# A change to a kernel

A Trainium2 kernel in Tile for eight cores. Each change is traced through the code before it is run; then its result is given, and at the end why.

## The inputs

From the reference program:

~~~python
D_MODEL = 1024
BATCH = 1
SEQ = 128
DEPTH = 2
DEC_BATCH = 1
DEC_SEQ = 1024
PAST_LEN = 128
GRID_W = 64
HEAD_DIM = 64
N_ATT_HEADS = 4
ATT_WIDTH = N_ATT_HEADS * 2 * HEAD_DIM
N_FOURIER_GROUPS = 4
FOURIER_GROUP_DIM = 64
FOURIER_WIDTH = N_FOURIER_GROUPS * FOURIER_GROUP_DIM
N_GMLP_HEADS = 4
GMLP_HEAD_DIM = 64
GMLP_WIDTH = N_GMLP_HEADS * GMLP_HEAD_DIM
CHUNK = 128
MIX_WIDTH = ATT_WIDTH + FOURIER_WIDTH + GMLP_WIDTH
IN_WIDTH = 4 * ATT_WIDTH + 2 * FOURIER_WIDTH + 3 * GMLP_WIDTH
ROPE_THETA = 10000.0
DEEPNORM_ALPHA = (2.0 * DEPTH) ** 0.25
DEEPNORM_BETA = (8.0 * DEPTH) ** -0.25
LN_EPS = 1e-5
RMS_EPS = 1e-5
BLOCK_Q = 128
kernel_name = 'hybrid_diffattn_fnet_gmlp_flow_step'
_drawn_inputs = setup_float32
def setup_float32(seed: int = 0) -> dict:
    key = jax.random.key(0)
    ks = jax.random.split(key, 20)
    f32 = jnp.float32
    def nrm(k, shape, s):
        return jax.random.normal(k, shape, f32) * s
    return {
        'x_prompt': nrm(ks[0], (BATCH, SEQ, D_MODEL), 1.0),
        'x_sample': nrm(ks[1], (DEC_BATCH, DEC_SEQ, D_MODEL), 1.0),
        'c': nrm(ks[2], (DEC_BATCH, D_MODEL), 1.0),
        'cache_k': nrm(ks[3], (DEC_BATCH, DEPTH, N_ATT_HEADS, PAST_LEN, 2 * HEAD_DIM), 1.0),
        'cache_v': nrm(ks[4], (DEC_BATCH, DEPTH, N_ATT_HEADS, PAST_LEN, 2 * HEAD_DIM), 1.0),
        'c_ctx': nrm(ks[5], (D_MODEL,), 1.0),
        'w_ada': nrm(ks[6], (DEPTH, D_MODEL, 3 * D_MODEL), D_MODEL ** -0.5),
        'b_ada': nrm(ks[7], (DEPTH, 3 * D_MODEL), 0.02),
        'w_in': nrm(ks[8], (DEPTH, D_MODEL, IN_WIDTH), D_MODEL ** -0.5),
        'w_out': nrm(ks[9], (DEPTH, MIX_WIDTH, D_MODEL), DEEPNORM_BETA * MIX_WIDTH ** -0.5),
        'lam_q1': nrm(ks[10], (DEPTH, HEAD_DIM), 0.1),
        'lam_k1': nrm(ks[11], (DEPTH, HEAD_DIM), 0.1),
        'lam_q2': nrm(ks[12], (DEPTH, HEAD_DIM), 0.1),
        'lam_k2': nrm(ks[13], (DEPTH, HEAD_DIM), 0.1),
        'subln_w': 1.0 + nrm(ks[14], (DEPTH, 2 * HEAD_DIM), 0.02),
        'fourier_w': nrm(ks[15], (DEPTH, N_FOURIER_GROUPS, FOURIER_GROUP_DIM, FOURIER_GROUP_DIM), FOURIER_GROUP_DIM ** -0.5),
        'gmlp_ws': nrm(ks[16], (DEPTH, N_GMLP_HEADS, CHUNK, CHUNK), CHUNK ** -0.5),
        'gmlp_bs': nrm(ks[17], (DEPTH, N_GMLP_HEADS, CHUNK), 0.02),
        'ln_g': 1.0 + nrm(ks[18], (DEPTH, D_MODEL), 0.02),
        'ln_b': nrm(ks[19], (DEPTH, D_MODEL), 0.02),
    }
def setup_float32(seed=0):
    import zlib
    import numpy as np
    out = dict(_drawn_inputs(seed))
    spreads = {}
    factors = {'cache_k': 6.319,
     'cache_v': 5.984,
     'lam_q1': 8.0,
     'lam_k1': 8.0,
     'lam_q2': 5.034,
     'lam_k2': 4.164,
     'subln_w': 8.0,
     'gmlp_bs': 8.0}
    for name, (base, spread) in spreads.items():
        noise = np.random.default_rng([zlib.crc32(name.encode()), seed]).standard_normal(out[name].shape)
        drawn = base * np.exp(spread * noise) if base else spread * noise
        out[name] = __import__('jax').numpy.asarray(drawn.astype(out[name].dtype))
    for name, factor in factors.items():
        out[name] = (out[name] * factor).astype(out[name].dtype)
    return out
def setup_inputs():
    return {k: jnp.asarray(v).astype(jnp.bfloat16) for k, v in setup_float32(0).items()}
~~~

## The kernel

This version passes the check below. Parts that the changes do not touch are left out, as marked.

~~~python
import math
import numpy as np
import ml_dtypes
import concourse.bass as bass
from concourse import mybir
BF = mybir.dt.bfloat16
F32 = mybir.dt.float32
I32 = mybir.dt.int32
ALU = mybir.AluOpType
ACTF = mybir.ActivationFunctionType
AX = mybir.AxisListType
G8 = [list(range(8))]
SH = ("core_a", "core_b", "hbm")
R = 144
ALPHA = 4.0 ** 0.25
EPS = 1e-5
def input_shard_spec():
    return {
        "x_prompt": (None, SH, None),
        "x_sample": (None, SH, None),
        "w_ada": (None, None, SH),
        "b_ada": (None, SH),
    }
def _consts():
    bf = ml_dtypes.bfloat16
    common = np.zeros((128, 512), np.float64)
    common[:, 0:128] = np.eye(128)
    k = np.arange(128)
    common[k, 128 + (k ^ 16)] = 1.0
    c = np.arange(64)
    ang = 2 * np.pi * ((c[:, None] * c[None, :]) % 64) / 64
    for g in range(2):
        common[g * 64:(g + 1) * 64, 256 + g * 64:256 + (g + 1) * 64] = np.cos(ang) / 8
        common[g * 64:(g + 1) * 64, 384 + g * 64:384 + (g + 1) * 64] = np.sin(ang) / 8
    per = np.zeros((8, 128, 288 + 2048), np.float64)
    inv = 10000.0 ** (-np.arange(16) / 16)
    p = np.arange(128)
    for r in range(8):
        n = r * 128 + np.arange(128)
        d = p % 64
        pos = np.where((d < 32)[:, None], (n // 64)[None, :], (n % 64)[None, :]).astype(np.float64)
        a = pos * inv[d % 16][:, None]
        sign = np.where((d % 32) < 16, -1.0, 1.0)[:, None]
        per[r, :, 0:128] = np.cos(a)
        per[r, :, 128:256] = np.sin(a) * sign
        nc_ = r * 16 + np.arange(16)
        ac = 2 * np.pi * ((p[:, None] * nc_[None, :]) % 128) / 128
        per[r, :, 256:272] = np.cos(ac) / math.sqrt(128)
        per[r, :, 272:288] = -np.sin(ac) / math.sqrt(128)
        for j in range(8):
            l = j * 128 + p
            al = 2 * np.pi * ((l[:, None] * n[None, :]) % 1024) / 1024
            per[r, :, 288 + j * 256:288 + j * 256 + 128] = np.cos(al) / 32
            per[r, :, 288 + j * 256 + 128:288 + (j + 1) * 256] = -np.sin(al) / 32
    return common.astype(bf), per.astype(bf)
def op(bank=None, after=(), since=None, cols=None, **alts):
    if "P" in alts and cols is None:
        cols = alts["P"] * 2400.0
    return bank, after, since, alts, cols
class Streams:
    LAT = 0.17
    TICK = 3.4133
    GROUPS = {"S0": ("S00", "S01", "S02"), "S1": ("S10", "S11", "S12")}
    def __init__(self, make):
        self.make = make
        self.reset()
    def reset(self, phase=0.0, prio={}):
        self.t = dict.fromkeys("PAVG", 0.0)
        self.ev = {}
        self.streams = []
        self.cur = 0.0
        self.owner = {}
        self.prio = prio
        self.phase = phase
        self.cols = {-1: 3100.0, -2: 3100.0}
        self.bank = dict.fromkeys(("z0", "z1") + self.GROUPS["S0"] + self.GROUPS["S1"], 0.0)
    def speed(self, t):
        k = int((t + self.phase) // self.TICK)
        if self.cols.get(k - 1, 0.0) < 3100.0:
            return 0.5
        return 0.8125 if self.cols.get(k - 2, 0.0) >= 3100.0 else 1.0
    def count(self, b, d, n):
        k = int((b + self.phase) // self.TICK)
        while n > 0:
            f = min(1.0, ((k + 1) * self.TICK - self.phase - b) / d) if d > 0 else 1.0
            self.cols[k] = self.cols.get(k, 0.0) + n * f
            n -= n * f
            d -= (k + 1) * self.TICK - self.phase - b
            b = (k + 1) * self.TICK - self.phase
            k += 1
            if d <= 1e-9:
                break
    def spawn(self, gen, name):
        r = next(gen, None)
        if r is not None:
            self.streams.append([gen, self.prio.get(name, 0.0), self.cur, r, name])
    def done(self, name):
        self.ev[name] = self.cur
    def free(self, tile):
        for k in self.owner.pop(id(tile))[0]:
            self.bank[k] = self.cur
    def start(self, ready, after, since):
        ts = [self.ev.get(a) if not isinstance(a, float) else a for a in after]
        return None if None in ts else max([ready if since is None else since] + ts)
    def find(self, kind, t0):
        if kind == "S":
            c = [(max(self.bank[k] for k in ks), ks) for ks in self.GROUPS.values() if all(self.bank[k] is not None for k in ks)]
            return min(c, default=None)
        c = [(max(self.bank[k], t0), (k,)) for k in ("z0", "z1") if self.bank[k] is not None]
        want = [self.start(r[2], r[3][1], r[3][2]) for r in self.streams if r[3][0] == "S"]
        if all(w is None or w > t0 + 2.5 for w in want):
            c += [(max(t, t0), (k,)) for k, t in self.bank.items() if k[0] == "S" and t is not None]
        return min(c, default=None)
    def run(self):
        while self.streams:
            best = None
            for i, (g, prio, ready, (kind, after, since, alts, cols), name) in enumerate(self.streams):
# ... lines 118 to 126 left out
                for e, d in alts.items():
                    b = max(t0, self.t[e])
                    key = (b + prio + (d if len(alts) > 1 else 0.0), prio, i)
                    if best is None or key < best[0]:
                        best = (key, i, e, b, d, ks)
# ... lines 132 to 140 left out
            self.cur = end
            st[2] = end if since is None else max(st[2], end)
            r = e
            if ks:
                r = self.make(ks[0][:2] if len(ks) == 3 else ks[0])
                for k in ks:
                    self.bank[k] = None
# ... lines 148 to 152 left out
def kernel(tc, ins, outs):
    nc = tc.nc
    V, S, T, P, Y = nc.vector, nc.scalar, nc.tensor, nc.gpsimd, nc.sync
# ... lines 156 to 158 left out
    with tc.sbuf_pool(name="w", bufs=1) as W, tc.sbuf_pool(name="a", bufs=1) as A, \
            tc.sbuf_pool(name="t", bufs=1) as B, tc.psum_pool(name="ps", bufs=2) as PS:
        pz = [PS.tile([128, 512], F32, tag="z%d" % i, name="z%d" % i, bufs=1) for i in range(2)]
        pS = [PS.tile([128, 1536], F32, tag="S%d" % i, name="S%d" % i, bufs=1) for i in range(2)]
        turn = [0, 0]
        def bank(tag):
            k = int(tag[1])
            if tag[0] == "z":
                return pz[k][:]
            return pS[k][:] if len(tag) == 2 else pS[k][:, 512 * int(tag[2]):512 * int(tag[2]) + 512]
        def shaped(a, shape, dt=F32):
            n = math.prod(shape[1:])
            a = (a if dt == F32 else a.bitcast(dt))[0:shape[0], 0:n]
            if len(shape) == 3:
                return a.rearrange("p (a b) -> p a b", a=shape[1])
            if len(shape) == 4:
                return a.rearrange("p (a b c) -> p a b c", a=shape[1], b=shape[2])
            return a
        def zt(shape=None, dt=F32):
            turn[0] ^= 1
            return shaped(bank("z%d" % turn[0]), shape or [128, 512], dt)
        def st():
            turn[1] ^= 1
            return bank("S%d" % turn[1])
        Q = Streams(bank)
        ET = mybir.EngineType
        with tc.manual_schedule(engines={ET.PE, ET.Activation, ET.DVE, ET.SP}):
            DEPTH = 3
            chain = []
            def dep(a, b, why):
                tc.add_manual_dep(a.ins, b.ins.name, mybir.DependencyInfo(mybir.DependencyClass.Sync, mybir.DependencyReason.DATA), reason=why)
            def ld(out, in_, after=None):
                i = Y.dma_start(out=out, in_=in_)
                if len(chain) >= DEPTH:
                    dep(i, chain[-DEPTH], "bounded load queue")
                if after is not None:
                    dep(i, after, "load order")
                chain.append(i)
            vr = A.tile([22, 128], BF, name="vr")
# ... lines 198 to 201 left out
            com = W.tile([128, 512], BF, name="com")
            Y.dma_start(out=com[:], in_=d_common[:, :])
            wada = [W.tile([128, 8, 384], BF, name=f"wada{l}", tag="wada") for l in range(2)]
            def load_wada(l, raw=False):
                (Y.dma_start if raw else ld)(out=wada[l][:], in_=ins["w_ada"][l].rearrange("(k p) c -> p k c", p=128))
            xr = B.tile([128, 1024], BF, name="xr", tag="xr", bufs=2)
            xc0 = A.tile([16, 1024], BF, name="xc0")
            Y.dma_start(out=xc0[:], in_=ins["x_prompt"][0])
            Y.dma_start(out=xr[:], in_=ins["x_sample"][0])
            load_wada(0, True)
            win = [{}, {}]
            def load_win(l, name, c0, n, after=None):
                if name in "kvqg" and len(name) == 1:
                    pair = "kv" if name in "kv" else "qg"
                    if pair not in win[l]:
                        win[l][pair] = W.tile([128, 8, 1024], BF, name=f"w{pair}{l}", tag=f"w{pair}")
                    o = 512 * pair.index(name)
                    t = win[l][pair][:, :, o:o + 512]
                else:
                    t = W.tile([128, 8, n], BF, name=f"w{name}{l}", tag=f"w{name}")[:]
# ... lines 222 to 225 left out
            def load_wout(l):
                t = W.tile([128, 8, 1024], BF, name=f"wout{l}", tag="wout")
                src = ins["w_out"][l].rearrange("(k p) c -> p k c", p=128)
                for k in (4, 6, 0, 2):
                    ld(t[:, k:k + 2, :], src[:, k:k + 2, :])
                win[l]["out"] = t
            load_win(0, "k", 512, 512)
            pid = Y.partition_id()
            per = W.tile([128, 288 + 2048], BF, name="per")
            per_src = d_per[bass.ds(pid, 1), :, :].rearrange("a p c -> (a p) c")
            ident = com[:, 0:128]
            perm = com[:, 128:256]
            cosT = per[:, 0:128]
            sinT = per[:, 128:256]
            onesk = W.tile([128, 128], BF, name="onesk")
            V.memset(onesk[:], 1.0 / 1024)
            ones1 = W.tile([128, 128], BF, name="ones1")
            V.memset(ones1[:], 1.0)
            epsT = W.tile([128, 1], F32, name="epsT")
            V.memset(epsT[:], EPS)
            def warm(n):
                z = zt()
                for _ in range(n):
                    T.matmul(z[:], onesk[:], wz[:], start=True, stop=True)
            wz = W.tile([128, 512], BF, name="wz")
            V.memset(wz[:], 0.0)
            warm(8)
            def rsqrt(out, v, eps):
                S.activation(out, v, ACTF.Ln, bias=eps)
                S.activation(out, out, ACTF.Exp, scale=-0.5)
            def rstd_rows(src, name):
                p = src.shape[0]
                bs = B.tile([p, 2, 6], F32, tag=name + "_b", name=name + "b")
                for i in range(2):
                    V.bn_stats(bs[:, i, :], src[:, 512 * i:512 * i + 512])
                mv = B.tile([p, 2], F32, tag=name + "_m", name=name + "m")
                V.bn_aggr(mv[:], bs[:].rearrange("p a b -> p (a b)"))
                rs = B.tile([p, 1], F32, tag=name + "_r", name=name + "_r")
                rsqrt(rs[:], mv[:, 1:2], epsT[0:p, 0:1])
                return mv[:, 0:1], rs[:, 0:1]
            def norm_rows(src, st=None):
                m, rs = st or rstd_rows(src, "ln" + str(src.shape[0]))
                n = B.tile([src.shape[0], 1024], BF, tag="nrm" + str(src.shape[0]), name="nrm")
                V.tensor_scalar(n[:], src, m, rs, ALU.subtract, ALU.mult)
                return n
            def bl(t, n):
                return t.unsqueeze(2).to_broadcast([t.shape[0], t.shape[1], n])
            def bm(t, n):
                return t.unsqueeze(1).to_broadcast([t.shape[0], n, t.shape[1]])
            def norm_cols(src, out):
                sq = B.tile([128, 8, 16], BF, tag="csq", name="csq")
                hi = B.tile([128, 8, 16], BF, tag="chi", name="chi")
# ... lines 278 to 285 left out
                m = B.tile([128, 2, 16], F32, tag="cm", name="cm")
                S.copy(m[:], ps[:])
                yield
                v_ = B.tile([128, 16], F32, tag="cv_", name="cv_")
                P.tensor_tensor(v_[:], m[:, 0, :], m[:, 0, :], ALU.mult)
                P.tensor_tensor(v_[:], m[:, 1, :], v_[:], ALU.subtract)
                rs = B.tile([128, 16], F32, tag="crs", name="crs")
                rsqrt(rs[:], v_[:], epsT[:, 0:1])
                yield
                t = B.tile([128, 8, 16], F32, tag="ct", name="ct")
# ... lines 296 to 301 left out
            cT = A.tile([128, 22], F32, name="cT")
            V.tensor_copy(cT[:], cT_ps[:])
            ce = A.tile([128, 16], F32, name="ce")
            S.activation(ce[:], cT[:, 0:16], ACTF.Exp, scale=-1.0)
            st128 = rstd_rows(xr[:], "ln128")
            V.tensor_scalar(ce[:], ce[:], 1e30, 1.0, ALU.min, ALU.add)
            V.reciprocal(ce[:], ce[:])
            sc = A.tile([128, 2, 8], BF, name="sc")
            V.tensor_mul(sc[:].rearrange("p a b -> p (a b)"), cT[:, 0:16], ce[:])
            def mod_mine(l):
                mp = zt([128, 3, 2])
                for t in range(3):
                    for k in range(8):
                        T.matmul(mp[:, t, :], wada[l][:, k, t * 128:(t + 1) * 128], sc[:, :, k], start=(k == 0), stop=(k == 7))
                mm = A.tile([128, 3, 2], F32, name=f"mm{l}")
                return mm, V.tensor_add(mm[:], mp[:], cT[:, 16 + 3 * l:19 + 3 * l].unsqueeze(2).to_broadcast([128, 3, 2]))
            def gather(dst, src, stream, pattern="R p f -> S p R f"):
                with tc.collective(replica_groups=G8, shared_outs=[dst], sems=1, stream=stream) as cc:
                    (recv,) = cc.sems
                    cc.remote_dma_broadcast_einops(dst, src, remote_sem=recv, repeat=pattern)
                    cc.wait_inc(recv, 16, acquire=[dst])
            modg = [A.tile([128, 8, 6], F32, name=f"modg{l}") for l in range(2)]
            n16 = norm_rows(xc0[:], st16)
            nrm = norm_rows(xr[:], st128)
            m0, m0i = mod_mine(0)
            gather(modg[0][:], m0[:].rearrange("p a b -> p (a b)"), "m")
            xcp = zt([128, 8, 16], BF)
            for k in range(8):
                T.transpose(xcp[:, k, :], xc0[:, k * 128:(k + 1) * 128], ident[0:16, 0:16])
            xc = B.tile([128, 8, 16], F32, tag="xc", name="xc", bufs=2)
            S.copy(xc[:], xcp[:])
            xcn_ = zt([128, 8, 16], BF)
            for k in range(8):
                T.transpose(xcn_[:, k, :], n16[:, k * 128:(k + 1) * 128], ident[0:16, 0:16])
            nc0 = B.tile([128, 8, 16], F32, tag="ct", name="ct")
            V.tensor_copy(nc0[:], xcn_[:])
            warm(6)
            ld(per[:, 0:288], per_src[:, 0:288], m0i)
            load_win(0, "v", 1024, 512, after=m0i)
            load_win(0, "q", 0, 512)
            v2 = A.tile([34, 128], BF, name="v2")
            P.dma_start(out=v2[0:16, :], in_=ins["ln_g"][:, :].rearrange("l (a b) -> (l a) b", b=128))
            P.dma_start(out=v2[16:32, :], in_=ins["ln_b"][:, :].rearrange("l (a b) -> (l a) b", b=128))
            P.dma_start(out=v2[32:34, :], in_=ins["subln_w"][:, :])
            lamt = A.tile([2, 4, 64], BF, name="lamt")
            for i, n in enumerate(["lam_q1", "lam_k1", "lam_q2", "lam_k2"]):
                P.dma_start(out=lamt[:, i, :], in_=ins[n][:, :])
            ck = A.tile([128, 2, 4, 128], BF, name="ck")
            cv = W.tile([128, 2, 4, 128], BF, name="cv")
            gw = A.tile([128, 2, 4, 128], BF, name="gw")
            wf = A.tile([128, 2, 2, 128], BF, name="wf")
            V.memset(wf[:], 0.0)
            bsT = W.tile([128, 2, 2, R], BF, name="bsT")
            bsf = A.tile([128, 2, 2, 128], BF, name="bsf")
            def load_cache(l):
                ld(out=ck[:, l], in_=ins["cache_k"][0, l].rearrange("h k d -> k h d"))
                ld(out=cv[:, l], in_=ins["cache_v"][0, l].rearrange("h k d -> k h d"))
            load_cache(0)
            def load_small(l):
                ld(out=gw[:, l], in_=ins["gmlp_ws"][l].rearrange("h p q -> p h q"))
                for half in range(2):
                    ld(
                        out=wf[half * 64:half * 64 + 64, l, :, half * 64:half * 64 + 64],
                        in_=ins["fourier_w"][l].rearrange("(p h) m e -> h m p e", h=2)[half])
                    ld(
                        out=bsf[half * 64:half * 64 + 64, l, :, :],
                        in_=ins["gmlp_bs"][l].rearrange("(p h) q -> h p q", h=2)[half].unsqueeze(0).to_broadcast([64, 2, 128]))
            def load_lnp(l):
                g_ = W.tile([128, 1024], BF, name=f"gR{l}", tag="gR")
                b_ = W.tile([128, 1024], BF, name=f"bR{l}", tag="bR")
                ld(out=g_[:], in_=ins["ln_g"][l:l + 1, :].to_broadcast([128, 1024]))
                ld(out=b_[:], in_=ins["ln_b"][l:l + 1, :].to_broadcast([128, 1024]))
                return g_, b_
            RL = (("f", 2048), ("m", 2816), ("gf", 2304), ("u", 2560), ("gm", 3072))
            def params_phases():
                v2p = zt([128, 34], BF)
                T.transpose(v2p[:], v2[:], ident[0:34, 0:34])
                V.tensor_copy(v2T[:], v2p[:])
                ones2 = A.tile([2, 128], F32, name="ones2")
                V.memset(ones2[:], 1.0)
                lp = A.tile([2, 2, 64], F32, name="lp")
                V.tensor_mul(lp[:], lamt[:, 0::2, :], lamt[:, 1::2, :])
                ls = A.tile([2, 2], F32, name="ls")
                V.reduce_sum(ls[:], lp[:], axis=AX.X)
                S.activation(ls[:], ls[:], ACTF.Exp)
                yield
                nl = A.tile([2, 1], F32, name="nl")
                V.tensor_sub(nl[:], ls[:, 1:2], ls[:, 0:1])
                i2 = A.tile([2, 2], F32, name="i2")
                V.tensor_scalar_mul(i2[:], ident[0:2, 0:2], nl[:, 0:1])
                yield
                nlp = zt([128, 2])
                T.matmul(nlp[:], ones2[:], i2[:], start=True, stop=True)
                for l in range(2):
                    V.tensor_scalar_add(nlam[:, l:l + 1], nlp[:, l:l + 1], -lam_init[l])
                    V.tensor_scalar_mul(idL[:, l, :], ident, nlam[:, l:l + 1])
                    V.tensor_scalar_mul(subs[:, l:l + 1], v2T[:, 32 + l:33 + l], (1.0 - lam_init[l]) * math.sqrt(128.0))
            v2T = A.tile([128, 34], F32, name="v2T")
            nlam = W.tile([128, 2], F32, name="nlam")
            subs = W.tile([128, 2], F32, name="subs")
            lam_init = [0.8 - 0.6 * math.exp(-0.3 * l) for l in range(2)]
            ckT = W.tile([128, 2, 4, 128], BF, name="ckT")
            wsT = W.tile([128, 2, 4, 128], BF, name="wsT")
            wsTo = W.tile([128, 2, 4, 16], BF, name="wsTo")
            cw = W.tile([128, 2, 2, 2, 128], BF, name="cw")
            pidp = S.partition_id()
            TIMES = [dict(kall=0., vall=1.5, fall=9.5, per=11., small=15.3, wout=21.5, wada1=26., ck1=32., wgf=0., wu=0., wgm=4.5, wg=8.2),
                     dict(kall=0., vall=3., fall=6.5, per=0., small=0., wout=0., wgf=0., wu=0., wgm=0., wg=0.)]
            PRIO = [dict(context=-2.41, context_kv=-2.04, flip0=-2.57, flip1=-2.36, flip2=-2.39, flip3=-2.17, fourier=-2.39, gate0=-2.39, gate2=-1.75, gate4=-2.36, gate6=-2.06, gateNone=-2.58, gate_row=-2.39, gmlp=-2.39, keep_warm=0.25, params_b=-2.39, prep_keys=-1.56, prep_next=0.0, scores0=-2.75, scores1=-2.39, scores2=-2.39, scores3=-2.1, split_rows=-2.39, tail=-2.31, values0=-2.34, values1=-2.39, values2=-2.39, values3=-2.39),
                    dict(context=-0.48, context_kv=-0.41, flip0=-1.15, flip1=-0.48, flip2=-1.18, flip3=-0.39, fourier=-0.48, gate0=-0.23, gate2=-0.48, gate4=-0.48, gate6=-0.48, gateNone=0.0, gate_row=-0.34, gmlp=-0.48, keep_warm=0.6, params_b=-0.81, scores0=-0.62, scores1=-0.48, scores2=-0.48, scores3=-0.48, split_rows=-0.49, tail=-0.47, values0=-0.48, values1=-0.6, values2=-0.48, values3=-0.63)]
            def trans4(src, dst, copy=None):
                pp = zt([128, 4, 128], BF)
                for h in range(4):
                    T.transpose(pp[:, h, :], src[:, h, :], ident)
                (copy or V.tensor_copy)(dst, pp[:])
            qcp = W.tile([128, 4, 32], BF, name="qcp")
            V.memset(qcp[:], 0.0)
            idL = W.tile([128, 2, 128], BF, name="idL")
            qp = W.tile([128, 2, 4, 128], BF, name="qp")
            V.memset(qp[:], 0.0)
            for l in range(2):
                w = win[l]
                lat = l == 1
                mg = modg[l][:].rearrange("p r (j m) -> p (r j) m", m=2)
                s1 = B.tile([128, 8, 2], F32, tag="s1", name="s1")
                V.tensor_scalar_add(s1[:], mg[:, 8:16, :], 1.0)
                hT = B.tile([128, 8, R], BF, tag="hT", name="hT")
                V.tensor_mul(nc0[:], nc0[:], bl(s1[:, :, 1], 16))
                V.tensor_add(hT[:, :, 128:R], nc0[:], bl(mg[:, 0:8, 1], 16))
                npb = [zt([128, 4, 128], BF) for _ in range(2)]
                for k in range(8):
                    T.transpose(npb[k % 2][:, k // 2, :], nrm[:, k * 128:(k + 1) * 128], ident)
                for k in range(8):
                    src = npb[k % 2][:, k // 2, :]
                    if k % 2 == 0:
                        V.tensor_scalar(hT[:, k, 0:128], src, s1[:, k, 0:1], mg[:, k, 0:1], ALU.mult, ALU.add)
                    else:
                        S.activation(hT[:, k, 0:128], src, ACTF.Identity, bias=mg[:, k, 0:1], scale=s1[:, k, 0:1])
                def proj(ps_ap, wt, col):
                    for k in range(8):
                        T.matmul(ps_ap, wt[:, k, col:col + 128], hT[:, k, :], start=(k == 0), stop=(k == 7))
                def rowproj(ps_ap, wt, c0, n):
                    for k in range(8):
                        T.matmul(ps_ap, hT[:, k, 0:128], wt[:, k, c0:c0 + n], start=(k == 0), stop=(k == 7))
                def ctxproj(ps_ap, wt, col):
                    for k in range(8):
                        T.matmul(ps_ap, wt[:, k, col:col + 128], hT[:, k, 128:R], start=(k == 0), stop=(k == 7))
                def two(s, i):
                    return s[:, 512 * i:512 * i + 288].rearrange("p (a b) -> p a b", a=2)
                pk = B.tile([128, 576], BF, tag="pk", name="pk")
                pp = params_phases() if l == 0 else iter(())
                s = st()
                for h in range(4):
                    proj(two(s, h // 2)[:, h % 2, :], w["k"], h * 128)
                ksb = B.tile([128, 4, R], BF, tag="ksb", name="ksb")
                t1 = B.tile([128, 4, 128], BF, tag="rk1", name="rk1")
                t2 = B.tile([128, 4, 128], BF, tag="rk2", name="rk2")
                for i in range(2):
                    S.copy(ksb[:, 2 * i:2 * i + 2, :], two(s, i))
                sw = [zt([128, 2, 128]) for _ in range(2)]
                for i in range(2):
                    sl = slice(2 * i, 2 * i + 2)
                    T.matmul(sw[i][:], perm, ksb[:, sl, 0:128], start=True, stop=True)
                    V.tensor_mul(t1[:, sl], ksb[:, sl, 0:128], bm(cosT, 2))
                    V.tensor_mul(t2[:, sl], sw[i][:], bm(sinT, 2))
                    V.tensor_add(pk[:, 256 * i:256 * i + 256].rearrange("p (a b) -> p a b", a=2), t1[:, sl], t2[:, sl])
                S.copy(pk[:, 512:576].rearrange("p (a b) -> p a b", a=4), ksb[:, :, 128:R])
                kall = W.tile([128, 8, 576], BF, name="kall", tag="kall")
                gather(kall[:], pk[:], "k")
                if l == 0:
                    pass
                next(pp, None)
                pv = B.tile([128, 576], BF, tag="pv", name="pv")
                s = st()
                rowproj(s[:, 0:512], w["v"], 0, 512)
                for t in range(4):
                    ctxproj(s[:, 512 + 16 * t:528 + 16 * t], w["v"], t * 128)
                S.copy(pv[:, 0:512], s[:, 0:512])
                V.tensor_copy(pv[:, 512:576], s[:, 512:576])
                vall = W.tile([128, 8, 576], BF, name="vall", tag="vall")
                gather(vall[:], pv[:], "v")
                next(pp, None)
                s = st()
                for h in range(4):
                    proj(two(s, h // 2)[:, h % 2, :], w["q"], h * 128)
                qsb = B.tile([128, 4, R], BF, tag="qsb", name="qsb")
                q1 = B.tile([128, 4, 128], F32, tag="rq1", name="rq1")
                q2 = B.tile([128, 4, 128], F32, tag="rq2", name="rq2")
                for i in range(2):
                    S.activation(qsb[:, 2 * i:2 * i + 2, :], two(s, i), ACTF.Copy, scale=0.125)
                sw = [zt([128, 2, 128]) for _ in range(2)]
                for i in range(2):
                    sl = slice(2 * i, 2 * i + 2)
# ... lines 495 to 520 left out
                pf = B.tile([128, 320], BF, tag="pf", name="pf")
                vm = B.tile([128, 8, 64], BF, tag="vm", name="vm")
# ... lines 523 to 525 left out
                for t in range(4):
                    wt = w["f"] if t < 2 else w["m"]
                    ctxproj(s[:, 1024 + 16 * t:1040 + 16 * t], wt, (t % 2) * 128)
                S.copy(pf[:, 0:256], s[:, 0:256])
                V.tensor_copy(pf[:, 256:320], s[:, 1024:1088])
                S.copy(vm[:, 0:4, :].rearrange("p a b -> p (a b)"), s[:, 512:768])
                fall = W.tile([128, 8, 320], BF, name="fall", tag="fall")
                gather(fall[:], pf[:], "f")
                sg = B.tile([128, 8, R], BF, tag="sg", name="sg")
                uT = B.tile([128, 2, R], BF, tag="uT", name="uT")
                mT = B.tile([128, 8, R], BF, tag="mT", name="mT")
                gB = B.tile([128, 1024], BF, tag="gB", name="gB")
                CP = {"A": S.copy, "V": V.tensor_copy, "G": P.tensor_copy}
                EG = {"V": V, "G": P}
                Q.reset((.5, 0.)[l], PRIO[l])
                def gates(*jobs):
                    for name, wt, c0, a, tag in jobs:
# ... lines 543 to 553 left out
                        zs = B.tile([128, 2, R], F32, tag={"a": "zsa", "b": "zsb", "c": "ksb", "d": "pk"}[tag], name="zs")
# ... lines 555 to 557 left out
                        e = B.tile([128, 2, R], F32, tag={"a": "tha", "b": "thb", "c": "qsb", "d": "pv"}[tag], name="th")
# ... lines 559 to 567 left out
                def scores(h, m):
# ... lines 569 to 573 left out
                    ng = B.tile([128, 1], F32, tag="ls_g", name="ng", bufs=8)
                    V.tensor_reduce(ng[:], s[:, 0:1152], axis=AX.X, op=ALU.max, negate=True)
                    yield op(A=1.2, after=[("aT", 0, j0) for j0 in (0, 5) if h == 3])
                    pe = B.tile([128, 1152], BF, tag="ls_p%d%d" % (h % 3, m), name="pe")
                    sm = B.tile([128, 1], F32, tag="ls_m", name="sm", bufs=8)
# ... lines 579 to 582 left out
                def flip(h, aT, j0, n):
                    tp = yield op("z", P=.055 * n)
                    tb = tp.bitcast(BF)
                    for j in range(n):
                        T.transpose(tb[:, 128 * j:128 * j + 128], probs[h, 1][0][:, (j0 + j) * 128:(j0 + j + 1) * 128], ident)
                    e = yield op(A=.055 + .106 * n, V=.065 + .067 * n)
                    CP[e](aT[:, j0:j0 + n, :], tb[:, 0:128 * n].rearrange("p (a b) -> p a b", a=n))
                    Q.free(tp)
                    Q.done(("aT", h, j0))
                def weights(s0, s1_, tag, bufs):
                    yield op(V=.08)
                    r1 = B.tile([128, 1], F32, tag=tag + "_r", name="r1", bufs=bufs)
                    V.reciprocal(r1[:], s1_[:])
                    yield op(V=.22)
                    d = B.tile([128, 128], BF, tag=tag + "_d", name="d1", bufs=bufs)
                    V.tensor_scalar(d[:], idL[:, l, :], s0[:, 0:1], r1[:, 0:1], ALU.mult, ALU.mult)
                    return d
                def rms(o_ps, s0, tag, bufs):
                    e_ = B.tile([128, 1], F32, tag=tag + "_e", name="e_", bufs=bufs)
                    P.tensor_scalar(e_[:], s0[:], s0[:, 0:1], 128.0 * EPS, ALU.mult, ALU.mult)
                    yield op(A=.26)
                    junk = B.tile([128, 128], BF, tag=tag + "_j", name="junk", bufs=2)
                    ss = B.tile([128, 1], F32, tag=tag + "_s", name="ss", bufs=bufs)
                    S.activation(junk[:], o_ps, ACTF.Square, accum_out=ss[:])
                    yield op(A=.19)
                    S.activation(ss[:], ss[:], ACTF.Ln, bias=e_[:, 0:1])
                    yield op(A=.10)
                    S.activation(ss[:], ss[:], ACTF.Exp, scale=-0.5)
                    return ss
                def values(h):
# ... lines 613 to 624 left out
                    aT = B.tile([128, 9, 128], BF, tag="aT%d" % (h % 2), name="aT")
# ... lines 626 to 629 left out
                    for j in range(9):
                        rhs = vall[:, j, 128 * h:128 * h + 128] if j < 8 else cv[:, l, h, :]
                        T.matmul(o, aT[:, j, :], rhs, start=(j == 0), stop=(j == 8))
                    Q.done(("av", h))
                    rs = yield from rms(o, s0, "lr", 4)
                    yield op(V=.2)
                    osb = B.tile([128, 128], BF, tag="osb", name="osb", bufs=4)
# ... lines 637 to 645 left out
                kcf = B.tile([128, 4, 8, 16], BF, tag="kcf", name="kcf")
                zcf = B.tile([128, 4, 8, 16], BF, tag="zcf", name="zcf")
                vc = B.tile([128, 512], BF, tag="vc", name="vc")
                kc = B.tile([128, 4, 128], BF, tag="kc", name="kc")
                def tr4(src, dst):
                    z_ = yield op("z", P=.3)
                    z = shaped(z_, [128, 4, 128], BF)
                    for t in range(4):
                        T.transpose(z[:, t, :], src[:, t].rearrange("p r i -> p (r i)") if len(src.shape) == 4 else src[:, t], ident)
                    e = yield op(A=.48, V=.35)
                    CP[e](dst, z)
                    Q.free(z_)
                def norm_cols(src, out):
                    t0 = Q.cur
                    yield op(A=.16)
                    hi = B.tile([128, 8, 16], BF, tag="chi", name="chi")
                    S.copy(hi[:], src)
                    yield op(since=t0, G=.38)
                    sq = B.tile([128, 8, 16], BF, tag="csq", name="csq")
# ... lines 665 to 671 left out
                    m = B.tile([128, 2, 16], F32, tag="cm", name="cm")
# ... lines 673 to 675 left out
                    v_ = B.tile([128, 16], F32, tag="cv_", name="cv_")
# ... lines 677 to 681 left out
                    rs = B.tile([128, 16], F32, tag="crs", name="crs")
# ... lines 683 to 686 left out
                    t = B.tile([128, 8, 16], F32, tag="ct", name="ct")
# ... lines 688 to 692 left out
                def context(xc, last):
# ... lines 694 to 698 left out
                    xa = B.tile([128, 8, 16], F32, tag="xa", name="xa")
                    P.tensor_scalar(xa[:], xc[:], ALPHA, 0.0, ALU.mult, ALU.add)
                    pr = []
                    for m in range(2):
# ... lines 703 to 709 left out
                        ng = B.tile([128, 1], F32, tag="cs_g", name="ng", bufs=2)
                        V.tensor_reduce(ng[:], z[:, 0:128], axis=AX.X, op=ALU.max, negate=True)
                        yield op(A=.35)
                        pe = B.tile([128, 128], BF, tag="cs_p", name="pe", bufs=2)
                        sm = B.tile([128, 1], F32, tag="cs_m", name="sm", bufs=2)
# ... lines 715 to 717 left out
                    (p0, s0), (p1, s1_) = pr
                    d = yield from weights(s0, s1_, "cw", 1)
                    b3 = yield op("z", P=.12, after=["vc"])
                    T.matmul(b3[:, 0:128], p0[:], ident, start=True, stop=False)
                    T.matmul(b3[:, 0:128], p1[:], d[:], start=False, stop=True)
                    e = yield op(A=.16, V=.2)
                    aTc = B.tile([128, 128], BF, tag="aTc", name="aTc")
                    CP[e](aTc[:], b3[:, 0:128])
                    yield op(P=.25)
                    for h in range(4):
                        T.matmul(b3[32 * h:32 * h + 32, 128:256], aTc[:, 32 * h:32 * h + 32], vc[:, 128 * h:128 * h + 128],
                                 start=True, stop=True, tile_position=(0, 32 * h))
                    rs = yield from rms(b3[:, 128:256], s0, "cr", 1)
                    yield op(V=.2)
                    oc = B.tile([128, 128], BF, tag="oc", name="oc")
# ... lines 733 to 747 left out
                    rc = B.tile([128, 8, 16], F32, tag="rc", name="rc")
# ... lines 749 to 752 left out
                    got = []
                    yield from norm_cols(rc[:], got)
                    yield op(G=.38)
                    xn = B.tile([128, 8, 16], F32, tag="xc", name="xc", bufs=2)
# ... lines 757 to 760 left out
                    if not last:
                        yield from norm_cols(xn[:], xcn)
                        return
                    yield op(A=.16)
                    xb = B.tile([128, 8, 16], BF, tag="xb", name="xb")
# ... lines 766 to 771 left out
                    xp_sb = B.tile([16, 1024], BF, tag="nrm16", name="xp_sb")
                    S.copy(xp_sb[:], xo2)
                    Q.free(z)
                    xp_all = W.tile([16, 8, 1024], BF, name="xp_all", tag="wqg")
                    gather(xp_all[:], xp_sb[:], "p")
                    Y.dma_start(out=outs[0][0].rearrange("(r p) f -> p r f", p=16), in_=xp_all[:])
                def context_kv():
                    yield op(V=.0, after=["zcf"])
                    yield from tr4(zcf, vc[:].rearrange("p (a b) -> p a b", a=4))
                    Q.done("vc")
                    yield from tr4(kcf, kc[:])
                    Y.dma_start(out=outs[3][0, l].rearrange("h k d -> k h d"), in_=vc[:].rearrange("p (h d) -> p h d", h=4))
                    Y.dma_start(out=outs[2][0, l].rearrange("h k d -> k h d"), in_=kc[:])
                fc = B.tile([128, 256], BF, tag="fc", name="fc")
                def split_rows():
                    yield op(G=.55, after=["fall"])
                    zf_ = B.tile([128, 4, 8, 16], BF, tag="zfc", name="zfc")
# ... lines 789 to 800 left out
                def fourier():
# ... lines 802 to 807 left out
                    zf = B.tile([128, 2, 2, R], BF, tag="zf", name="zf")
# ... lines 809 to 824 left out
                def gmlp():
                    yield op(A=.5, after=["vm"])
                    vsq = B.tile([128, 8, 64], F32, tag="rq2", name="vsq")
                    S.activation(vsq[:], vm[:], ACTF.Square)
                    vs = B.tile([128, 8], F32, tag="vs", name="vs")
                    vq = B.tile([128, 8], F32, tag="vq", name="vq")
# ... lines 831 to 838 left out
                    vt = B.tile([128, 8], F32, tag="vt", name="vt")
# ... lines 840 to 846 left out
                    vn = B.tile([128, 8, 64], BF, tag="vn", name="vn")
                    vd = B.tile([128, 8, 64], F32, tag="rq2", name="vd")
# ... lines 849 to 859 left out
                    gt_ = B.tile([128, 2, R], BF, tag="gt_", name="gt_")
# ... lines 861 to 867 left out
                def gate_row():
                    gd = B.tile([128, 8, 128], BF, tag="rq1", name="gd")
                    yield op(G=2.8)
                    for k in range(8):
                        P.tensor_scalar(gd[:, k, :], ident, mg[:, 16 + k, 0:1], 1.0, ALU.mult, ALU.mult)
                    for i in range(2):
                        gp = yield op("z", P=.22)
                        T.matmul(gp[:], ones1[:], gd[:, 4 * i:4 * i + 4, :], start=True, stop=True)
                        e = yield op(A=.48, V=.6)
                        CP[e](gB[:, 512 * i:512 * i + 512], gp[:])
                        Q.free(gp)
                    Q.done("gB")
                def params_b():
                    yield op(V=.0, after=["small"])
                    yield from tr4(gw[:, l], wsT[:, l])
                    yield op(A=.12)
                    S.copy(wsTo[:, l], wsT[:, l, :, bass.ds(pidp * 16, 16)])
# ... lines 885 to 899 left out
                def tail():
# ... lines 901 to 908 left out
                    rr = B.tile([128, 1024], F32, tag="rr", name="rr")
                    bs = B.tile([128, 2, 6], F32, tag="lnr_b", name="lnrb")
# ... lines 911 to 923 left out
                    for i in range(2):
                        yield op(since=ts[i], V=.6)
                        V.scalar_tensor_tensor(rr[:, sl[i]], xr[:, sl[i]], ALPHA, rr[:, sl[i]], ALU.mult, ALU.add)
                        ts[i] = Q.cur
                    for i in range(2):
                        yield op(since=ts[i], V=.6)
                        V.bn_stats(bs[:, i, :], rr[:, sl[i]])
                    yield op(V=.1)
                    mv = B.tile([128, 2], F32, tag="lnr_m", name="lnrm")
                    V.bn_aggr(mv[:], bs[:].rearrange("p a b -> p (a b)"))
                    t0 = Q.cur
                    yield op(A=.19)
                    rs = B.tile([128, 1], F32, tag="lnr_r", name="lnr_r")
                    S.activation(rs[:], mv[:, 1:2], ACTF.Ln, bias=epsT[:, 0:1])
                    yield op(A=.1)
                    S.activation(rs[:], rs[:], ACTF.Exp, scale=-0.5)
                    t1_ = Q.cur
                    for i in range(2):
                        yield op(since=t0, V=.6)
                        V.scalar_tensor_tensor(rr[:, sl[i]], rr[:, sl[i]], mv[:, 0:1], gR[:, sl[i]], ALU.subtract, ALU.mult)
                        ts[i] = Q.cur
                    xn = B.tile([128, 1024], BF, tag="xr", name="xr", bufs=2)
                    for i in range(2):
                        yield op(since=max(ts[i], t1_), V=.6)
                        V.scalar_tensor_tensor(xn[:, sl[i]], rr[:, sl[i]], rs[:, 0:1], bR[:, sl[i]], ALU.mult, ALU.add)
                        ts[i] = Q.cur
                    xrn.append(xn)
                    if l == 0:
                        bs = B.tile([128, 2, 6], F32, tag="ln128_b", name="ln128b")
                        for i in range(2):
                            yield op(since=ts[i], V=.6)
                            V.bn_stats(bs[:, i, :], xn[:, sl[i]])
                        yield op(V=.1)
                        mv = B.tile([128, 2], F32, tag="ln128_m", name="ln128m")
                        V.bn_aggr(mv[:], bs[:].rearrange("p a b -> p (a b)"))
                        yield op(A=.19)
                        rs = B.tile([128, 1], F32, tag="ln128_r", name="ln128_r")
                        S.activation(rs[:], mv[:, 1:2], ACTF.Ln, bias=epsT[:, 0:1])
                        yield op(A=.1)
                        S.activation(rs[:], rs[:], ACTF.Exp, scale=-0.5)
                        n = B.tile([128, 1024], BF, tag="nrm128", name="nrm")
                        t0 = Q.cur
                        for i in range(2):
                            yield op(since=t0, V=.25)
                            V.tensor_scalar(n[:, sl[i]], xn[:, sl[i]], mv[:, 0:1], rs[:, 0:1], ALU.subtract, ALU.mult)
                        xrn.append(n)
                        Q.done("end")
                def keep_warm():
                    while "end" not in Q.ev:
                        z = yield op("z", P=.22)
                        if "end" not in Q.ev:
                            T.matmul(z, onesk[:], wz[:], start=True, stop=True)
                        Q.free(z)
                def prep_next():
                    z_ = yield op("z", P=.3, cols=50.0, after=["wada1"])
                    mp = shaped(z_, [128, 3, 2])
                    for t in range(3):
                        for k in range(8):
                            T.matmul(mp[:, t, :], wada[1][:, k, t * 128:(t + 1) * 128], sc[:, :, k], start=(k == 0), stop=(k == 7))
                    yield op(V=.1)
                    m1 = A.tile([128, 3, 2], F32, name="mm1")
                    V.tensor_add(m1[:], mp, cT[:, 19:22].unsqueeze(2).to_broadcast([128, 3, 2]))
                    Q.free(z_)
                    gather(modg[1][:], m1[:].rearrange("p a b -> p (a b)"), "m")
                def prep_keys():
                    yield op(V=.0, after=["ck1"])
                    yield from tr4(ck[:, 1], ckT[:, 1])
                xrn = []
                for name, t in TIMES[l].items():
                    Q.ev[name] = t
                for h in range(4):
                    for m in range(2):
                        Q.spawn(scores(h, m), "scores%d" % h)
                for h in range(4):
                    Q.spawn(values(h), "values%d" % h)
                for job in (("wgf", w["gf"], 0, 4, "a"), ("wu", w["u"], 0, None, "a"), ("wg", w["g"], 0, 0, "c"),
                            ("wgm", w["gm"], 0, 6, "b"), ("wg", w["g"], 256, 2, "d")):
                    Q.spawn(gates(job), "gate%s" % job[3])
                for g_ in (context(xc, l == 1), context_kv(), split_rows(), fourier(), gmlp(), gate_row(), params_b(), tail(), keep_warm()) + ((prep_next(), prep_keys()) if l == 0 else ()):
                    Q.spawn(g_, g_.__name__)
                Q.run()
                xc = xcn[0]
                xr = xrn[0]
                if l == 0:
                    nc0, nrm = xcn[1], xrn[1]
                    gR, bR = load_lnp(1)
                    load_wout(1)
            xs_all = W.tile([128, 8, 1024], BF, name="xs_all", tag="wkv")
            gather(xs_all[:], xr[:], "x")
            Y.dma_start(out=outs[1][0].rearrange("(r p) f -> p r f", p=128), in_=xs_all[:])
~~~

## The check

Each version is built for the chip and then run in the instruction-level simulator with its race detector on. The run must end, and the outputs must be finite and agree with the reference within bounds. A version can fail by a data race, a semaphore race, a deadlock, NaN or inf, wrong values, a read of memory that it has not written, or a refusal by the build. The simulator fills memory that was never written with NaN and refuses most reads of bytes that still belong to an earlier tile. Tile gives a tile its slot at its first write; tiles of one tag take their slots in the order in which the code first writes them, while other ready work may be reordered; a deadlock over slots is found when the kernel is built.

## Change 1, to the kernel above

~~~diff
--- before.py
+++ after.py
@@ -3,6 +3,7 @@
 import ml_dtypes
 import concourse.bass as bass
 from concourse import mybir
+from concourse.replica_groups import get_cc_xor_peer_info
 BF = mybir.dt.bfloat16
 F32 = mybir.dt.float32
 I32 = mybir.dt.int32
@@ -407,8 +408,8 @@
             pidp = S.partition_id()
             TIMES = [dict(kall=0., vall=1.5, fall=9.5, per=11., small=15.3, wout=21.5, wada1=26., ck1=32., wgf=0., wu=0., wgm=4.5, wg=8.2),
                      dict(kall=0., vall=3., fall=6.5, per=0., small=0., wout=0., wgf=0., wu=0., wgm=0., wg=0.)]
-            PRIO = [dict(context=-2.41, context_kv=-2.04, flip0=-2.57, flip1=-2.36, flip2=-2.39, flip3=-2.17, fourier=-2.39, gate0=-2.39, gate2=-1.75, gate4=-2.36, gate6=-2.06, gateNone=-2.58, gate_row=-2.39, gmlp=-2.39, keep_warm=0.25, params_b=-2.39, prep_keys=-1.56, prep_next=0.0, scores0=-2.75, scores1=-2.39, scores2=-2.39, scores3=-2.1, split_rows=-2.39, tail=-2.31, values0=-2.34, values1=-2.39, values2=-2.39, values3=-2.39),
-                    dict(context=-0.48, context_kv=-0.41, flip0=-1.15, flip1=-0.48, flip2=-1.18, flip3=-0.39, fourier=-0.48, gate0=-0.23, gate2=-0.48, gate4=-0.48, gate6=-0.48, gateNone=0.0, gate_row=-0.34, gmlp=-0.48, keep_warm=0.6, params_b=-0.81, scores0=-0.62, scores1=-0.48, scores2=-0.48, scores3=-0.48, split_rows=-0.49, tail=-0.47, values0=-0.48, values1=-0.6, values2=-0.48, values3=-0.63)]
+            PRIO = [dict(context=-0.89, context_kv=-0.89, flip0=-1.36, flip1=-0.86, flip2=-0.89, flip3=-1.13, fourier=-0.93, gate0=-0.89, gate2=-0.78, gate4=-0.89, gate6=-0.89, gateNone=-0.89, gate_row=-0.89, gmlp=-0.92, keep_warm=0.05, params_b=-1.27, prep_keys=-0.02, prep_next=0.0, scores0=-0.89, scores1=-0.89, scores2=-0.89, scores3=-0.89, split_rows=-0.89, tail=-0.89, values0=-0.89, values1=-0.89, values2=-0.89, values3=-0.89),
+                    dict(context=-0.37, context_kv=-0.3, flip0=-1.03, flip1=-0.51, flip2=-0.63, flip3=-0.38, fourier=-0.19, gate0=-0.37, gate2=-1.77, gate4=-0.37, gate6=-0.37, gateNone=-0.37, gate_row=0.0, gmlp=-0.49, keep_warm=0.6, params_b=-0.82, scores0=-1.34, scores1=-0.37, scores2=-0.37, scores3=-0.37, split_rows=-0.37, tail=-0.03, values0=-0.37, values1=-0.37, values2=-0.29, values3=-0.37)]
             def trans4(src, dst, copy=None):
                 pp = zt([128, 4, 128], BF)
                 for h in range(4):
@@ -1009,5 +1010,19 @@
                     gR, bR = load_lnp(1)
                     load_wout(1)
             xs_all = W.tile([128, 8, 1024], BF, name="xs_all", tag="wkv")
-            gather(xs_all[:], xr[:], "x")
+            V.tensor_copy(xs_all[:, 0, :], xr[:])
+            with tc.collective(replica_groups=G8, shared_outs=[xs_all[:]], sems=1, stream="x") as cc:
+                (recv,) = cc.sems
+                peers = {}
+                for arm in tc.SwitchCoreId([ET.Pool], n=128):
+                    r = arm.logical % 8
+                    if r:
+                        to = get_cc_xor_peer_info(arm.logical, r, node_id_4=arm.node_id_4)
+                        cc.remote_dma(xs_all[:, r, :], xr[:], remote_sem=recv, pid=to.peer_pid,
+                                      routing_id=to.peer_routing_id, dma_engine_mask=to.peer_dma_mask)
+                    else:
+                        cc.wait_entry_barrier(synchronizes=[xs_all[:]])
+                        n_in = sum(get_cc_xor_peer_info(arm.logical ^ x, x, node_id_4=arm.node_id_4).peer_dma_mask.bit_count()
+                                   for x in range(1, 8))
+                        cc.wait_inc(recv, n_in, acquire=[xs_all[:]])
             Y.dma_start(out=outs[1][0].rearrange("(r p) f -> p r f", p=128), in_=xs_all[:])
~~~

### Trace

1. The diff, hunk by hunk.
 - Import: adds `get_cc_xor_peer_info`, a build-time helper.
 - `PRIO`: new floats for both layers, under the same 29 names in the first dict and 27 in the second. No buffer or semaphore is named.
 - Final exchange: `gather(xs_all[:], xr[:], "x")` is replaced by `V.tensor_copy(xs_all[:, 0, :], xr[:])` and a collective with one semaphore `recv` and a Pool switch over 128 core ids. It touches `xs_all` (tag `wkv`, [128, 8, 1024] BF), `xr` and `recv`. The store to `outs[1]` is unchanged.

2. PRIO, names. `Q.spawn` looks up `self.prio.get(name, 0.0)`. `prep_next` and `prep_keys` are spawned only for `l == 0`, and the second dict lacks them before and after. Nothing can raise a lookup error.

3. PRIO, order. Can a new emission order break a dependency? Values enter only the key `(b + prio + ..., prio, i)`, which picks among operations already eligible. A generator's own steps stay in order. Cross-generator edges use names: `scores` of head 3 waits for `("aT", 0, j0)`, `context` for `"vc"`, and `vc` follows `"zcf"`. PSUM is held by `self.bank[k] = None` until `Q.free`, so no priority gives one bank to two holders. The bodies of `run`, `scores` and `values` are partly left out; the printed parts do not make priority a condition for eligibility.

4. PRIO, rotating tags. `probs` tiles use `"ls_p%d%d" % (h % 3, m)`, so head 3 reuses head 0's tiles. Its `after=[("aT", 0, 0), ("aT", 0, 5)]` is printed and independent of priority: both flips of head 0 are emitted first. `aT%d" % (h % 2)` gives head 2 the tile of head 0, and `Q.done(("av", h))` comes after head 0's nine matmuls; the wait paired with it lies in left-out lines. The small `ls_g` and `ls_m` tiles have eight buffers for eight score jobs per layer. Nothing printed turns the new numbers into a fault.

5. Slot and local copy. `xs_all` takes 8 × 1024 × 2 = 16384 bytes per partition, as the `kv` weight tile does, so space does not grow. Its first write is now the local VectorE copy, not the collective. The earlier `wkv` readers are layer 1's k and v projections, long issued, and Tile orders the slot's hand-over. The copy reads `xr = xrn[0]`, layer 1's `xn`, both halves of which VectorE writes in `tail`. The Trainium skill's "VectorE: DVE Perf Modes" says that DRAIN does not make a same-engine read after write safe; a semaphore does, and Tile generates that dependency from the tile access. Shapes are [128, 1024] BF on both sides, both in SBUF, so the copy is legal.

6. Sends by hand. An arm has `r = arm.logical % 8`.
 - Logical 1: r = 1, xor peer 1 ^ 1 = 0, source `xr`, destination slot 1 on core 0.
 - Logical 4: r = 4, peer 0, slot 4.
 - Logical 7: r = 7, peer 0, slot 7.
 - Logical 13 (another placement): r = 5, peer 8, the first core of its group of eight.
 Every nonzero rank sends to rank 0. No two sends share a slot, and rank 0's slot 0 holds its local copy. On core 0 the eight writers are disjoint and cover the whole tile. `xs_all[:, r, :]` and `xr[:]` each have 1024 elements per partition.

7. Can a send land before core 0 has released the old weights? The replaced `gather` issued its remote broadcast with no explicit entry wait inside its collective, so that send relies on the collective's entry synchronisation. Rank 0 sends nothing and calls `cc.wait_entry_barrier(synchronizes=[xs_all[:]])` explicitly, consuming the same barrier. `shared_outs=[xs_all[:]]` ties its readiness to the tile, which core 0's VectorE copy has already made the new owner. The builder's inner rule is not printed, but each arm contains either a remote send or the explicit wait.

8. The count on `recv`. The receiver sums `get_cc_xor_peer_info(arm.logical ^ x, x, ...).peer_dma_mask.bit_count()` for x = 1..7. On logical 0 the first trip is the info for sender 1 with xor 1, exactly the call sender 1 makes as `(arm.logical=1, r=1)`. The middle trip is `(4, 4)`, the last `(7, 7)`. Each term is therefore the number of engines in that sender's own `dma_engine_mask`. The Trainium skill's "DMA: Bandwidth & Descriptors" says that each participating engine posts a strongly ordered +1 after its data and that only the full count means all data landed. Provided one increment per mask bit, the wait is for the total of all seven. Several DMAs share one semaphore, which that page warns of for partial thresholds; here only the complete sum releases the wait, so no sender's increments can stand in for another's. The fixed 16 of the old `gather` belonged to a different primitive, the broadcast, so the differing constant is no contradiction.

9. Deadlock. Rank 0 waits for seven sends. Senders need only the entry barrier and their own `xr`, not rank 0's wait. Ranks 1 to 7 have no `wait_inc`, and nobody increments their `recv`. No cycle forms.

10. The store on core 0. `Y.dma_start(out=outs[1]...)` reads all of `xs_all`. The `acquire=[xs_all[:]]` on the full count orders slots 1 to 7, and the VectorE copy orders slot 0. Core 0 writes rows r·128..r·128+127 from slot r, which is rank order as in the old gather.

11. The store on cores 1 to 7. Core 1 writes its slot 0 with its own `xr`, and nothing writes slots 1 to 7 there. Its store still reads all eight. Physically those bytes last held layer 1's `kv` weights, finite values, so core 1's copy of `outs[1]` is wrong. Does this fail the check? Two facts decide: whether the outputs of cores other than rank 0 are compared, and whether the simulator treats those bytes as still owned by the earlier tile. `xs_all` as a whole is declared a shared output of the collective, and the slot was handed over by the local write, which argues against a stale-ownership refusal. The explicit one-receiver design, with only rank 0 acquiring, makes sense only where rank 0's output is the one taken. Neither fact is printed; this is the real exposure.

12. The source. Could `xr` be overwritten while a send reads it? No writer of tag `xr` follows it, since the loop has ended. The two readers, the VectorE copy and the remote DMA, do not conflict.

13. Weighing. PRIO alters eligible order only; sends, slots and counts agree on rank 0. The riskiest new access is the store's read of `xs_all`: on rank 0 `cc.wait_inc(recv, n_in, acquire=[xs_all[:]])` closes it, while on the other ranks it reads unfilled slots. Should those ranks be examined, a stale read (G) comes first, wrong values (F) next. With rank 0 as the evident receiver of the result, the forecast is a narrow pass.

Verdict before the run: it passes the check (chance of passing: 57 in 100).

### Result

The version read memory that it had not written, or went out of bounds.

~~~text
concourse.bass_interp.WorkerFailure: Worker process crashed during simulation: 2 (exit code 1), 3 (exit code 1), 4 (exit code 1), 5 (exit code 1), 6 (exit code 1), 7 (exit code 1), 8 (exit code 1)
Worker 2 raised RuntimeError: Attempt to read data for sbuf tensor xs_all_2145 (id: 316) accessed memory that's potentially conflicting with
- wkv1_493 (line 218, id: 78)
(The other workers' errors are in this exception's `raised`, and on stderr.)
~~~

## Why change 1 failed

Another version passed the same check. Against the failing version:

~~~diff
--- before.py
+++ after.py
@@ -1025,4 +1025,5 @@
                         n_in = sum(get_cc_xor_peer_info(arm.logical ^ x, x, node_id_4=arm.node_id_4).peer_dma_mask.bit_count()
                                    for x in range(1, 8))
                         cc.wait_inc(recv, n_in, acquire=[xs_all[:]])
-            Y.dma_start(out=outs[1][0].rearrange("(r p) f -> p r f", p=128), in_=xs_all[:])
+            with tc.If(pid == 0):
+                Y.dma_start(out=outs[1][0].rearrange("(r p) f -> p r f", p=128), in_=xs_all[:])
~~~

The message names the pair: reading `xs_all` met bytes that still belong to `wkv1`, the layer-1 `kv` weight tile of the same tag `wkv`. After the change, `V.tensor_copy(xs_all[:, 0, :], xr[:])` writes one slot of eight on every core. The other seven slots are targets of `cc.remote_dma(xs_all[:, r, :], ...)`, and every nonzero rank sends to its xor-`r` peer, which is rank 0. So seven slots are filled on rank 0 only. On the seven other cores nothing writes slots 1 to 7, yet the unconditional `Y.dma_start(out=outs[1][0]..., in_=xs_all[:])` reads all eight. Seven workers crashed, 2 to 8, which fits ranks 1 to 7 if workers count from 1. The deciding rule is the check's: most reads of bytes that still belong to an earlier tile are refused, this store's among them.

The repair's `with tc.If(pid == 0):` with the store inside it removes that read from the seven cores. It cures the fault there rather than silencing the check: only rank 0 holds the full result, and only rank 0 now stores it.

On a chip, by the code, the seven cores would read leftover bytes of `wkv1` in SBUF and store them as seven of their eight row blocks. Whether that spoils the result depends on whether those cores' `outs[1]` is the same memory as rank 0's or is used at all, which is not printed; not run.

The trace in hindsight. Step 11 found the very read and the very earlier owner, then went wrong: "the slot was handed over by the local write, which argues against a stale-ownership refusal". That assumed that one write to slot 0, or the declaration `shared_outs=[xs_all[:]]`, makes all eight slots the new tile's. The stated check settles it: the simulator refuses most reads of bytes that still belong to an earlier tile, this store's among them, and a write of 2048 of 16384 bytes per partition frees no others. Step 11 also treated comparison of the other ranks' outputs as decisive; the refusal precedes any comparison. Step 13 then let "rank 0 as the evident receiver" outweigh an unconditional store that all cores execute.

Step 10 holds for rank 0. Steps 7 and 8 argued from the mask count and the barrier; rank 0's is not among the reported crashes, and the passing version keeps those lines. Step 9 wrote that rank 0 waits and that nobody increments `recv` on ranks 1 to 7. By default `cc.wait_inc` executes nothing and holds this core's later accesses of the acquired buffer; and where the arms of a switch announce different totals, the join pads the smaller ones up to the largest, so the store after it on ranks 1 to 7 also waits for that count and gets it. The step's conclusion, no deadlock, stands.

Step 1 miscounted the `PRIO` names: the first dict has 28 and the second 26. The names are the same before and after, as it said, so nothing rests on the count.

To carry over. When an exchange that fills the whole tile on every core becomes a gather to one core, list for each core which slots of the destination it gets, and check that every later read of the whole tile is confined to the core that gets them all.
